# A change to a kernel

A Trainium2 kernel in Tile. Each change is traced through the code before it is run; then its result is given, and at the end why.

## The inputs

From the reference program:

~~~python
D_MODEL = 1024
BATCH = 1
SEQ = 1024
DEPTH = 2
DEC_BATCH = 1
DEC_SEQ = 32
PAST_LEN = 512
CHUNK = 64
HEAD_DIM = 64
H_A = 8
N_IDX_HEADS = 8
D_IDX = 64
TOPK_MAX = 256
T5_BUCKETS = 32
T5_MAX_DIST = 128
H_B = 8
DK_B = 64
DV_B = 64
CONV_B = 4
H_C = 8
DK_C = 32
DV_C = 64
H_D = 8
BAND_CHUNKS = 8
REL_CLIP = 128
D_FF = 2816
CONV_FF = 3
N_EVEN = (DEPTH + 1) // 2
N_ODD = DEPTH // 2
ALPHA = (2 * DEPTH) ** 0.25
BETA_INIT = (8 * DEPTH) ** -0.25
W_A = H_A * HEAD_DIM
W_B = H_B * DV_B
W_C = H_C * DV_C
W_D = H_D * HEAD_DIM
EVEN_SIZES = (W_A, W_A, W_A, N_IDX_HEADS * D_IDX, D_IDX, N_IDX_HEADS, 2 * H_B * DK_B + W_B, H_B, H_B, W_B)
ODD_SIZES = (H_C * DK_C, H_C * DK_C, W_C, H_C, H_C, W_C, 3 * W_D)
kernel_name = 'hybrid_dsa_gdn_mlstm_band_streaming_step'
~~~

The reference program's inputs, by name, type and shape:

~~~text
x_prompt: float32 [1, 1024, 1024]
x_sample: float32 [1, 32, 1024]
cache_a_k: float32 [1, 1, 512, 8, 64]
cache_a_v: float32 [1, 1, 512, 8, 64]
cache_a_kidx: float32 [1, 1, 512, 64]
state_b_s: float32 [1, 1, 8, 64, 64]
state_b_conv: float32 [1, 1, 3, 1536]
state_c_c: float32 [1, 1, 8, 32, 64]
state_c_n: float32 [1, 1, 8, 32]
state_c_m: float32 [1, 1, 8]
cache_d_k: float32 [1, 1, 512, 8, 64]
cache_d_v: float32 [1, 1, 512, 8, 64]
state_ffn_conv: float32 [2, 1, 2, 5632]
w_in_even: float32 [1, 1024, 4184]
w_out_even: float32 [1, 1024, 1024]
t5_bias: float32 [32, 8]
b_conv_w: float32 [1, 4, 1536]
b_a_log: float32 [1, 8]
b_dt_bias: float32 [1, 8]
b_norm_w: float32 [1, 64]
w_in_odd: float32 [1, 1024, 3088]
w_out_odd: float32 [1, 1024, 1024]
c_i_bias: float32 [1, 8]
c_f_bias: float32 [1, 8]
c_norm_w: float32 [1, 64]
d_rel_bias: float32 [1, 257, 8]
ln_mix_g: float32 [2, 1024]
ln_mix_b: float32 [2, 1024]
ln_ffn_g: float32 [2, 1024]
ln_ffn_b: float32 [2, 1024]
ffn_w_up: float32 [2, 1024, 5632]
ffn_conv_w: float32 [2, 3, 5632]
ffn_w_down: float32 [2, 2816, 1024]
~~~

## The kernel

This version passes the check below. Parts that the changes do not touch are left out, as marked.

~~~python
import numpy as np
from contextlib import ExitStack
import concourse.bass as bass
import concourse.tile as tile
from concourse import mybir
F32 = mybir.dt.float32
F32R = mybir.dt.float32r
I32 = mybir.dt.int32
BF16 = mybir.dt.bfloat16
U32 = mybir.dt.uint32
AF = mybir.ActivationFunctionType
ALU = mybir.AluOpType
AX = mybir.AxisListType
PSUM = bass.MemoryType.PSUM
T = 1056
GR = [(0, 384), (384, 384), (768, 288)]
TT = [(i * 128, 128) for i in range(8)] + [(1024, 32)]
GT = [(0, 1, 2), (3, 4, 5), (6, 7, 8)]
ALPHA = (2 * 2) ** 0.25
NF = 22
MT = 24 * T / 2.4
class Fill:
    def __init__(self, gen):
        self.gen, self.due, self.total = gen, 0.0, 0.0
    def run(self, ns):
        self.due += ns
        while self.due > 0 and self.gen:
            x = next(self.gen, None)
            if x is None:
                self.gen = None
                break
            self.due -= x
            self.total += x
def pipeline(units, depth, tick=lambda: None, gap=1):
    live = []
    units = iter(units)
    more = True
    since = gap
    while live or more:
        since += 1
        if more and len(live) < depth and (since > gap or not live):
            since = 1
            u = next(units, None)
            if u is None:
                more = False
            else:
                live.append(u)
        for u in live[::-1]:
            try:
                next(u)
# ... lines 51 to 56 stand in the diff
        nc = self.nc
        p = self.pool
        self.const = p("const", 1)
        self.wraw = p("wraw", 2)
        self.wsp = p("wsp", 3)
        self.tp = p("tp", 2)
        self.small = p("small", 2)
# ... lines 64 to 68 left out
        self.ident = self.const.tile([128, 128], F32, name="ident")
        nc.gpsimd.affine_select(self.ident, one, pattern=[[1, 128]], base=0, channel_multiplier=-1,
                                compare_op=ALU.is_equal, fill=0.0)
    def pool(self, name, bufs, space=bass.MemoryType.SB, es=None, side=None):
        return (es or self.es).enter_context(
            self.tc.tile_pool(name=name, bufs=bufs, space=space, side=side, reuse_waits="tile"))
    def split(self, hi, lo, src):
        self.nc.scalar.activation(hi, src, AF.Copy)
        self.nc.vector.tensor_tensor(lo, src, hi.bitcast(F32), op=ALU.subtract)
# ... lines 78 to 84 left out
        raw = self.wraw.tile([128, 1024], F32, name="wraw")
        nc.sync.dma_start(raw, ap)
        hi = self.wsp.tile([128, 1024], F32R, name="whi")
        lo = self.wsp.tile([128, 1024], F32R, name="wlo")
        self.split(hi, lo, raw)
        return hi, lo
    def t_tiles(self):
        return [[self.tp.tile([128, 2, 4, GR[g][1]], F32R, name=f"T{g}") for _ in range(2)] for g in range(3)]
    def dense(self, jobs, X, skew=0, hook=None):
# ... lines 94 to 139 left out
    def rsqrt(self, v, n, p, eps, mul=1.0):
        nc = self.nc
        sm = self.small
        a = sm.tile([128, n], F32, name=f"rsa{n}")
        y = sm.tile([128, n], F32, name=f"rsy{n}")
        t = sm.tile([128, n], F32, name=f"rst{n}")
        a, y, t = a[:p], y[:p], t[:p]
        nc.vector.tensor_scalar(a, v, mul, eps, op0=ALU.mult, op1=ALU.add)
        nc.vector.tensor_scalar(t.bitcast(I32), a.bitcast(I32), 1, None, op0=ALU.logical_shift_right)
        nc.vector.tensor_scalar(y.bitcast(I32), t.bitcast(I32), -1, 0x5f3759df, op0=ALU.mult, op1=ALU.add)
        nc.vector.tensor_scalar(a, a, -0.5, None, op0=ALU.mult)
        for _ in range(3):
            nc.vector.tensor_tensor(t, y, y, op=ALU.mult)
            nc.vector.tensor_tensor(t, t, a, op=ALU.mult)
            nc.vector.scalar_tensor_tensor(y, t, 1.5, y, op0=ALU.add, op1=ALU.mult)
        return y
    def ln_rows(self, r, p, gb):
# ... lines 157 to 162 left out
        rs = self.rsqrt(mv[:p, 1:2], 1, p, 1e-5)
        nc.vector.scalar_tensor_tensor(r[:p], r[:p], mv[:p, 0:1], gb[0][:p], op0=ALU.subtract, op1=ALU.mult)
        nc.vector.scalar_tensor_tensor(r[:p], r[:p], rs, gb[1][:p], op0=ALU.mult, op1=ALU.add)
    def ps(self):
        return self.pa.tile([128, 512], F32, name="pa")
# ... lines 168 to 180 left out
        nc, A = self.nc, self.A
# ... lines 182 to 271 left out
    def ev_copy(self, dst, scale=1.0, func=AF.Copy):
# ... lines 273 to 286 left out
                l = self.stage.tile([128, 384], F32R, name="sl")
# ... lines 288 to 296 left out
                l = self.stage.tile([128, 384], F32R, name="sl")
# ... lines 298 to 314 left out
    def att_cache(self, ck, D, j):
        nc = self.nc
        if True:
            for c in range(0, 512, 256):
                st = self.stage.tile([128, 384], F32, name="vst")
                h = self.stage.tile([128, 384], F32R, name="sh")
                l = self.stage.tile([128, 384], F32R, name="sl")
                nc.sync.dma_start(st[:, :256], ck[j, :, c:c + 256])
                self.split(h[:, :256], l[:, :256], st[:, :256])
                nc.sync.dma_start(D[1][0, j, :, 1024 + c:1280 + c], h[:, :256].bitcast(F32))
                nc.sync.dma_start(D[1][1, j, :, 1024 + c:1280 + c], l[:, :256].bitcast(F32))
    def odd_mlstm(self, X, D, e1, hook):
        nc, A = self.nc, self.A
# ... lines 328 to 375 left out
                F = gp.tile([8, T], F32, name="F")
# ... lines 377 to 497 left out
                sq = w2.tile([128, 8, 64], F32, name="sq")
# ... lines 499 to 521 left out
    def attend(self, D, vout, cv, tiles, bias, M):
# ... lines 523 to 541 left out
        def unit(h, t, k0, nk, nn, q, k, on, sm):
            j = h // 2
            r = slice(64 * (h % 2), 64 * (h % 2) + 64)
            t0, P = TT[t]
            nf = nk - nn
            cuts = [(c, min(512, nf - c)) for c in range(0, nf, 512)] + [(nf, nn)]
            s = ab.tile([128, 1024], F32, name="s", bufs=4)
            mx = self.small.tile([128, 4], F32, name="mx", bufs=4)
            for i, (c, n) in enumerate(cuts):
                p = self.ps()
                nc.tensor.matmul(p[:P, :n], q[:, t0:t0 + P], k[:, k0 + c:k0 + c + n], start=True, stop=False)
                nc.tensor.matmul(p[:P, :n], q[r, t0:t0 + P], KL[j][r, k0 + c:k0 + c + n], start=False, stop=True)
                nc.vector.tensor_tensor_reduce(
                    out=s[:P, c:c + n], in0=p[:P, :n], in1=bias(t, h, c if c < nf else None, n), scale=1.0,
                    scalar=mx[:P, i - 1:i] if i else 1e30, op0=ALU.add, op1=ALU.min, accum_out=mx[:P, i:i + 1])
            nc.scalar.activation(s[:P, :nk], s[:P, :nk], AF.Exp, bias=mx[:P, len(cuts) - 1:len(cuts)], scale=-1.0,
                                 accum_out=sm[:P, t, h % 2:h % 2 + 1])
            yield
            yield
            kt = [(c, min(128, nk - c)) for c in range(0, nk, 128)]
            pT = ab.tile([128, 8, 128], F32, name="pT")
            for b in range(0, len(kt), 4):
                p = self.ps()
                pv = p.rearrange("p (a q) -> p a q", q=128)
                nb = kt[b:b + 4]
                nfull = len([x for x in nb if x[1] == 128])
                for a, (c, n) in enumerate(nb):
                    nc.tensor.transpose(pv[:n, a, :P], s[:P, c:c + n], self.ident[:P, :P])
                if nfull:
                    self.copy(b % 8 == 4, pT[:, b:b + nfull, :P], pv[:, :nfull, :P])
                if nfull < len(nb):
                    n = nb[-1][1]
                    self.copy(b % 8 == 4, pT[:n, b + nfull, :P], pv[:n, nfull, :P])
            yield
            po = self.pmm.tile([128, 512], F32, name="mm")
            for i, (c, n) in enumerate(kt):
                nc.tensor.matmul(po[:P, 0:64], pT[:n, i, :P], V[j][:n, k0 // 128 + i, r],
                                 start=(i == 0), stop=(i == len(kt) - 1))
            self.copy(1, on[:P, t, h % 2], po[:P, 0:64])
        def units():
# ... lines 582 to 585 left out
                    on = ab.tile([128, 9, 2, 64], F32, name="on", bufs=1)
                    sm = self.small.tile([128, 9, 2], F32, name="sum")
# ... lines 588 to 597 left out
        def finish(j, on, sm):
# ... lines 599 to 604 left out
            for g in range(3):
                p = self.ps()
                o = 0
                for t in GT[g]:
                    P = TT[t][1]
# ... lines 610 to 614 left out
    def load_bias(self, es, name, far):
        nc, A = self.nc, self.A
# ... lines 617 to 619 left out
        H = {}
# ... lines 621 to 634 left out
    def band(self, D, M):
        nc, A = self.nc, self.A
        with ExitStack() as es:
# ... lines 638 to 644 left out
            def bias(t, h, c, n):
# ... lines 646 to 652 left out
    def out_proj(self, w, M, xsrc, l, rows, after):
        nc, A = self.nc, self.A
        for t, (t0, p) in enumerate(TT):
            nc.sync.dma_start(rows[t][:p], xsrc[t0:t0 + p])
        with ExitStack() as es:
# ... lines 658 to 662 left out
                raw = self.wraw.tile([128, 1024], F32, name="wraw")
# ... lines 664 to 668 left out
            for g in range(3):
                for t in GT[g]:
                    t0, p = TT[t]
                    o = t0 - GR[g][0]
                    for h in range(2):
# ... lines 674 to 681 left out
                        nc.vector.scalar_tensor_tensor(r, r, ALPHA, ps[:p], op0=ALU.mult, op1=ALU.add)
                    after(t, gb)
    def even(self, X, D, e1, hook):
        nc, A = self.nc, self.A
# ... lines 686 to 694 stand in the diff
            cp = self.pool("cv", 1, es=ce, side="right")
            cw = cp.tile([128, 12, 4], F32, name="cw")
            hi0 = cp.tile([128, 12, 3], F32, name="hi0")
            ho = cp.tile([128, 12, 6], F32, name="ho")
            nc.sync.dma_start(cw, A["b_cw"])
            nc.sync.dma_start(hi0, A["b_hist"])
            ie = ExitStack()
            ip = self.pool("ix", 1, es=ie, side="right")
            ge = ExitStack()
            gp = self.pool("ixg", 1, es=ge, side="right")
# ... lines 705 to 708 left out
            def ev0(g, ps):
                g0, n = GR[g]
                R = slice(96, 104)
# ... lines 712 to 722 left out
            def evq(j):
                def f(g, ps):
                    g0, n = GR[g]
                    for h in range(2):
                        r, o = slice(64 * h, 64 * h + 64), slice(64 - 64 * h, 128 - 64 * h)
                        q = qs[:, 2 * j + h, g0:g0 + n]
                        nc.scalar.activation(q[r], ps[r], AF.Copy, scale=0.125)
                        nc.vector.scalar_tensor_tensor(q[o], ps[r], 0.125, q[r].bitcast(F32),
                                                       op0=ALU.mult, op1=ALU.subtract)
                return f
# ... lines 733 to 738 stand in the diff
                        nc.gpsimd.tensor_copy(h[:, 1027:1030], hi0[:, m])
                    h = H[m]
                    if g < 2:
                        nc.scalar.activation(h[:, 3 + 384 * g:387 + 384 * g], ps, AF.Copy)
                        return
                    nc.scalar.activation(h[:, 771:1027], ps[:, :256], AF.Copy)
                    nc.scalar.activation(h[:, 1030:1062], ps[:, 256:288], AF.Copy)
                    nc.gpsimd.tensor_copy(ho[:, m, 0:3], h[:, 1024:1027])
                    nc.gpsimd.tensor_copy(ho[:, m, 3:6], h[:, 1059:1062])
                    c = cp.tile([128, 1059], F32, name="c")
                    nc.scalar.activation(c, h[:, 0:1059], AF.Copy, scale=cw[:, m, 0:1])
                    for j in (1, 2, 3):
                        nc.vector.scalar_tensor_tensor(c, h[:, j:j + 1059], cw[:, m, j:j + 1], c,
                                                       op0=ALU.mult, op1=ALU.add)
                    nc.scalar.activation(h[:, 0:1059], c, AF.Tanh, scale=0.5)
# ... lines 754 to 762 stand in the diff
                    st = self.stage.tile([128, 384], F32, name="vst")
                    nc.scalar.activation(st[:, :n], ps, AF.Tanh, scale=0.5)
                    nc.vector.scalar_tensor_tensor(Y["y"][:, j, g0:g0 + n], st[:, :n], 1.0, ps,
                                                   op0=ALU.add, op1=ALU.mult)
                return ev
            Y = {}
# ... lines 769 to 772 left out
            conv = len(jobs)
            jobs += [(W[17 + j], evz(j)) for j in range(4)]
            fill = Fill(self.dense(jobs, X, 2, hook))
            for c in range(0, 512, 256):
# ... lines 777 to 797 stand in the diff
        R = slice(96, 104)
        self.al = gp.tile([128, 2], F32, name="al")
        nc.sync.dma_start(self.al[R, 0:1], A["b_dt"])
        nc.sync.dma_start(self.al[R, 1:2], A["b_al"])
        nc.gpsimd.memset(S, 0.0)
    def gates(self, cp, gp, S, N, egl):
        nc, A = self.nc, self.A
        R = slice(96, 104)
# ... lines 806 to 814 left out
        nc.scalar.activation(e, e, AF.Exp, scale=-1.0)
        nc.scalar.activation(e, e, AF.Ln, bias=1.0)
# ... lines 817 to 821 left out
        last = gp.tile([128, 17], F32, name="last")
# ... lines 823 to 836 left out
        for t, (t0, P) in enumerate(TT):
            p = self.ps()
            nc.tensor.transpose(p[:P, 0:104], S[:, t0:t0 + P], self.ident[0:104, 0:104])
            nc.tensor.transpose(p[:P, 128:136], gc[R, t0:t0 + P], self.ident[R, R])
            nc.vector.tensor_copy(N[:P, t, 0:16], p[:P, 64:80])
            nc.vector.tensor_copy(N[:P, t, 16:24], p[:P, 128:136])
            nc.vector.tensor_copy(N[:P, t, 32:40], p[:P, 96:104])
        nc.vector.tensor_scalar(N[:, :, 0:8], N[:, :, 0:8], 8 ** -0.5, None, op0=ALU.mult)
# ... lines 845 to 850 stand in the diff
    def scores(self, ip, gp, qs, ki, N, fill):
        nc = self.nc
        sc = {}
        for t in self.SEL:
            nk = 544 if t == 8 else 128 * (t + 1)
            sc[t] = ip.tile([128, nk], F32, name=f"sc{t}"), nk
            if t == 8:
                nc.gpsimd.memset(sc[t][0], 0.0)
        def unit(t, c, n):
            s, nk = sc[t]
            t0, P = TT[t]
            o = c if t < 8 else (T + c if c < 512 else 1024)
            for h in range(8):
                r = slice(64 * (h % 2), 64 * (h % 2) + 64)
                p = self.ps()
                nc.tensor.matmul(p[:P, :n], qs[:, h, t0:t0 + P], ki[:, 0, o:o + n], start=True, stop=False)
                nc.tensor.matmul(p[:P, :n], qs[r, h, t0:t0 + P], ki[r, 1, o:o + n], start=False, stop=True)
                x = gp.tile([128, 512], F32, name="x", bufs=3)
                nc.scalar.activation(x[:P, :n], p[:P, :n], AF.Relu)
                w = N[:P, t, h:h + 1]
                if h == 0:
                    nc.vector.tensor_scalar(s[:P, c:c + n], x[:P, :n], w, 0.0, op0=ALU.mult, op1=ALU.add)
                else:
                    nc.vector.scalar_tensor_tensor(s[:P, c:c + n], x[:P, :n], w, s[:P, c:c + n],
                                                   op0=ALU.mult, op1=ALU.add)
                yield
            if t < 8 and c + n == nk:
                nc.vector.memset(s[0:64, nk - 64:nk], -3e38)
        pipeline((unit(t, c, min(512, sc[t][1] - c)) for t in self.SEL for c in range(0, sc[t][1], 512)), 2,
                 lambda: fill.run(700))
        return sc
# ... lines 882 to 888 stand in the diff
        thr = ip.tile([128, n], F32, name="thr")
        neg = ip.tile([128, n], F32, name="neg")
        cnt = ip.tile([128, n], F32, name="cnt")
        kc = ip.tile([128, n], F32, name="kc")
        k2 = ip.tile([128, n], F32, name="k2")
# ... lines 894 to 954 left out
        for i, t in enumerate(SEL):
            s, nk = sc[t]
            P = TT[t][1]
# ... lines 958 to 962 left out
            nc.vector.tensor_tensor_scan(cs, eq, eq, 0.0, op0=ALU.add, op1=ALU.max)
            nc.vector.scalar_tensor_tensor(eq, cs, cnt[:P, i:i + 1], eq, op0=ALU.is_le, op1=ALU.mult)
            nc.vector.scalar_tensor_tensor(eq, s[:P], th, eq, op0=ALU.is_gt, op1=ALU.add)
            nc.vector.tensor_scalar(mk, eq, 1.0, -1e30, op0=ALU.subtract, op1=ALU.mult)
            if t < 8:
# ... lines 968 to 977 stand in the diff
        cm = cp.tile([128, 4, 128], F32, name="cm")
        nc.sync.dma_start(cm, A["gmask"])
        nw = cp.tile([128, 1], F32, name="nw")
        nc.sync.dma_start(nw, A["b_nw"])
        nc.vector.tensor_scalar(nw, nw, 0.5, None, op0=ALU.mult)
        Ss = [cp.tile([128, 4, 128], F32, name=f"S{i}") for i in range(2)]
        nc.gpsimd.memset(Ss[0], 0.0)
# ... lines 985 to 1069 stand in the diff
                    p = self.ps()
                    pv = p.rearrange("p (h k t) -> p h k t", h=2, k=2)
                    for i in range(2):
                        h = 4 * b + 2 * i + a
# ... lines 1074 to 1144 stand in the diff
            for p_ in range(2 if t < 8 else 1):
                Lc = min(64, L)
                r = slice(64 * p_, 64 * p_ + Lc)
                ro = slice(64 - 64 * p_, 64 - 64 * p_ + Lc)
# ... lines 1149 to 1167 left out
                U = self.ps()
# ... lines 1169 to 1172 left out
                for a in range(2):
                    ra = slice(64 * a, 64 * a + 64)
                    nc.vector.tensor_tensor(S[ra, :, 64 * a:64 * a + 64], sd[ra],
                                            U[ra, 0:256].rearrange("p (j d) -> p j d", d=64), op=ALU.add)
                for h in range(8):
                    nc.tensor.matmul(W[ro, h * 64:h * 64 + 64], B[r, h, r], vn[r, h], start=False, stop=(h == 7),
# ... lines 1179 to 1187 stand in the diff
                nc.vector.memset(ms, 0.0)
            nc.vector.tensor_reduce(ms[rr], sq[rr], axis=AX.X, op=ALU.add)
            rs = self.rsqrt(ms, 8, 128, 1e-6, 1 / 64)
            nc.gpsimd.tensor_tensor(on[rr], on[rr], bc(rs[rr], 64), op=ALU.mult)
            yield
            p = self.ps()
            pv = p.rearrange("p (j t) -> p j t", t=128)
            for j in range(4):
                nc.tensor.transpose(pv[:, j, rr], on[rr, 2 * j:2 * j + 2], self.ident[rr, rr])
            for a in range(2 if t < 8 else 1):
# ... lines 1198 to 1204 stand in the diff
    def dsa(self, D, M):
        nc, A = self.nc, self.A
        with ExitStack() as es:
            bp, get = self.load_bias(es, "a", A["a_far"])
# ... lines 1209 to 1212 left out
            sel = bp.tile([128, o], BF16, name="sel")
# ... lines 1214 to 1225 left out
            def bias(t, h, c, n):
                P = TT[t][1]
# ... lines 1228 to 1245 left out
def prep(I):
    c = np.ascontiguousarray
    D = {}
# ... lines 1249 to 1289 left out
    D["b_dt"] = c(I["b_dt_bias"].reshape(8, 1))
    D["b_al"] = c(I["b_a_log"].reshape(8, 1))
    D["b_cw"] = c(I["b_conv_w"].reshape(4, 12, 128).transpose(2, 1, 0))
    D["b_hist"] = c(I["state_b_conv"].reshape(3, 12, 128).transpose(2, 1, 0))
    D["b_nw"] = c(np.tile(I["b_norm_w"].reshape(64, 1), (2, 1)))
    D["b_s0"] = c(I["state_b_s"].reshape(4, 128, 64).transpose(1, 0, 2))
# ... lines 1296 to 1308 stand in the diff
    def t5(rel):
        n = np.abs(rel)
        big = 8 + (np.log(np.maximum(n, 1).astype(np.float32) / 8).astype(np.float32)
                   / np.float32(np.log(16)) * 8).astype(np.int32)
        return np.where(rel > 0, 16, 0) + np.where(n < 8, n, np.minimum(big, 15))
# ... lines 1314 to 1317 left out
        D[n] = c(I[n])
    return D
def build(tc, A, layers=(0, 1), final=None):
    with ExitStack() as es:
        k = K(tc, A, es)
        nc = k.nc
        X = k.t_tiles()
        load_x(k, X)
        hook = None
        xres = A["x_n"]
# ... lines 1328 to 1334 stand in the diff
                else:
                    y = k.odd_mlstm(X, D, e1, hook)
                M = k.t_tiles()
                for i, (g0, n) in enumerate(GR):
# ... lines 1339 to 1344 left out
            with ExitStack() as e2:
                rp = k.pool("rows", 1, es=e2)
                rows = [rp.tile([128, 1024], F32, name=f"r{t}") for t in range(9)]
                def after(X, out):
                    def toT(g):
                        X[g] = [k.tp.tile([128, 2, 4, GR[g][1]], F32R, name=f"T{g}") for _ in range(2)]
                        k.rows_to_T(g, rows, X)
                    def f(t, gb):
                        t0, p = TT[t]
# ... lines 1354 to 1362 left out
                X = [None] * 3
# ... lines 1364 to 1373 left out
def finish(O):
# ... lines 1375 to 1380 left out
    ak, av, dk, dv, ki = kT(O["a_k_out"]), vN(O["a_v_out"]), kT(O["d_k_out"]), vN(O["d_v_out"]), O["a_ki_out"].T
    bs = O["b_s_out"].transpose(0, 2, 1, 3).reshape(2, 8, 64, 64)
    bc = O["b_conv_out"].reshape(128, 12, 2, 3).transpose(2, 3, 1, 0).reshape(2, 3, 1536)
    cc = O["c_c_out"].transpose(0, 2, 1, 3).reshape(2, 8, 32, 64)
    cn = O["c_n_out"].transpose(0, 2, 1, 3).reshape(2, 8, 32)
    cm = O["c_m_out"].T
# ... lines 1387 to 1398 left out
    D = prep({n: np.asarray(a) for n, a in inputs.items()})
    arrays, A = {}, {}
    for n, a in D.items():
        arrays[f"in_{n}_dram"] = a
        A[n] = nc.dram_tensor(f"in_{n}_dram", a.shape, mybir.dt.from_np(a.dtype), kind="ExternalInput").ap()
    for n, s in OUTS.items():
        A[n] = nc.dram_tensor(f"{n}_dram", s, F32, kind="ExternalOutput").ap()
# ... lines 1406 to 1409 left out
~~~

## The check

Each version is built for the chip and then run in the instruction-level simulator with its race detector on. The run must end, and the outputs must be finite and agree with the reference within bounds. A version can fail by a data race, a semaphore race, a deadlock, NaN or inf, wrong values, a read of memory that it has not written, or a refusal by the build. The simulator fills memory that was never written with NaN and refuses most reads of bytes that still belong to an earlier tile. Tile gives a tile its slot at its first write; tiles of one tag take their slots in the order in which the code first writes them, while other ready work may be reordered; a deadlock over slots is found when the kernel is built.

## Change 1, to the kernel above

~~~diff
--- before.py
+++ after.py
@@ -51,6 +51,22 @@
             except StopIteration:
                 live.remove(u)
             tick()
+def streams(*parts):
+    parts = [(iter(units), depth, []) for units, depth in parts]
+    more = True
+    while more:
+        more = False
+        for units, depth, live in parts:
+            if len(live) < depth:
+                u = next(units, None)
+                if u is not None:
+                    live.append(u)
+            for u in live[::-1]:
+                try:
+                    next(u)
+                except StopIteration:
+                    live.remove(u)
+            more = more or bool(live)
 class K:
     def __init__(self, tc, A, es):
         self.tc, self.nc, self.A, self.es = tc, tc.nc, A, es
@@ -686,9 +702,17 @@
         W = A["w_even"]
         if True:
             yp = self.pool("ev", 1, es=e1)
-            N = yp.tile([128, 9, 48], F32, name="N")
+            N = yp.tile([128, 9, 64], F32, name="N")
             egl = yp.tile([128, 4, 17], F32, name="egl")
+            SS = yp.tile([128, 9, 16], F32, name="SS")
+            nc.gpsimd.memset(SS, 1.0)
+            two = yp.tile([128, 2], F32, name="two")
+            nc.gpsimd.memset(two, 0.0)
+            for h in range(2):
+                nc.gpsimd.memset(two[64 * h:64 * h + 64, h:h + 1], 1.0)
             self.gcd = self.tc.dram_tile([8, T], F32, name="gcd")
+            self.gda = [self.tc.dram_tile([64 * 2064], F32, name=f"dA{i}") for i in range(9)]
+            self.gdz = self.tc.dram_tile([2, 9, 64, 256], F32, name="dZ")
             self.cvd = self.tc.dram_tile([12, 128, T], F32, name="cvd")
             self.msd = self.tc.dram_tile([9, 128, 1024], BF16, name="msd")
             ce = ExitStack()
@@ -733,6 +757,8 @@
             H = {}
             def evc(m):
                 def ev(g, ps):
+                    if g == 1 and m - 1 in H:
+                        sums(m - 1)
                     if g == 0:
                         h = H[m] = cp.tile([128, 1062], F32, name="h", bufs=2)
                         nc.gpsimd.memset(h[:, 0:3], 0.0)
@@ -754,9 +780,22 @@
                     nc.vector.scalar_tensor_tensor(c, h[:, 0:1059], 1.0, c, op0=ALU.add, op1=ALU.mult)
                     nc.sync.dma_start(self.cvd[m, :, 0:1024], c[:, 0:1024])
                     nc.sync.dma_start(self.cvd[m, :, 1024:T], c[:, 1027:1059])
+                    if m < 8:
+                        nc.scalar.activation(h[:, 0:1059], c, AF.Square)
+                    else:
+                        H.pop(m)
                     if m == 11:
                         nc.sync.dma_start(A["b_conv_out"], ho)
                 return ev
+            def sums(m):
+                h = H.pop(m)
+                p = self.ps()
+                for t, (t0, P) in enumerate(TT):
+                    o = t0 if t < 8 else 1027
+                    nc.tensor.matmul(p[:P, 2 * t:2 * t + 2], h[:, o:o + P], two, start=True, stop=True)
+                for pr, ts in ((slice(0, 128), slice(0, 8)), (slice(0, 32), slice(8, 9))):
+                    nc.vector.tensor_copy(SS[pr, ts, 2 * m:2 * m + 2],
+                                          p[pr, 2 * ts.start:2 * ts.stop].rearrange("p (t a) -> p t a", a=2))
             def evz(j):
                 def ev(g, ps):
                     g0, n = GR[g]
@@ -777,21 +816,26 @@
                 st = self.stage.tile([128, 384], F32, name="vst")
                 nc.sync.dma_start(st[:, :256], A["a_cki"][:, c:c + 256])
                 self.split(ki[:, 0, T + c:T + 256 + c], ki[:, 1, T + c:T + 256 + c], st[:, :256])
+            zero = gp.tile([128, 512], F32, name="x", bufs=3)
+            nc.gpsimd.memset(zero, 0.0)
+            for c in range(0, 1032, 344):
+                nc.sync.dma_start(self.gda[0].rearrange("(p c) -> p c", p=128)[:, c:c + 344], zero[:, :344])
             fill.run(first * MT + 1)
             sc = self.scores(ip, gp, qs, ki, N, fill)
             ge.close()
-            for j in range(4):
-                self.att_cache(A["a_ck"], D, j)
+            y = Y["y"] = self.pool("y", 1, es=e1).tile([128, 4, T], F32, name="y")
             with ExitStack() as te:
                 tp = self.pool("tk", 2, es=te, side="right")
-                for _ in self.topk(ip, tp, sc):
-                    fill.run(min(4000, conv * MT - fill.total - fill.due))
+                for i, _ in enumerate(self.topk(ip, tp, sc)):
+                    if i in (4, 8, 12, 16):
+                        self.att_cache(A["a_ck"], D, i // 4 - 1)
+                    fill.run(5000)
             ie.close()
-            y = Y["y"] = self.pool("y", 1, es=e1).tile([128, 4, T], F32, name="y")
             fill.run(1e9)
             ce.close()
+            self.stages.close()
             with ExitStack() as e2:
-                self.gdn(N, egl, y, e2, fill)
+                self.gdn(N, SS, egl, y, e2)
             return y
     def gates_init(self, gp, S):
         nc, A = self.nc, self.A
@@ -845,6 +889,8 @@
         nc.scalar.activation(N[:, :, 8:16], N[:, :, 8:16], AF.Tanh, scale=0.5)
         nc.vector.tensor_scalar(N[:, :, 8:16], N[:, :, 8:16], 0.5, 0.5, op0=ALU.mult, op1=ALU.add)
         nc.vector.tensor_scalar(N[:, :, 40:48], N[:, :, 8:16], -1.0, None, op0=ALU.mult)
+        nc.vector.tensor_scalar(N[:, :, 48:56], N[:, :, 8:16], 0.5, None, op0=ALU.mult)
+        nc.vector.tensor_scalar(N[:, :, 56:64], N[:, :, 16:24], -1.0, None, op0=ALU.mult)
         nc.scalar.activation(N[:, :, 24:32], N[:, :, 16:24], AF.Exp)
         nc.scalar.activation(N[:, :, 32:40], N[:, :, 32:40], AF.Exp)
     SEL = (8, 2, 3, 4, 5, 6, 7)
@@ -882,7 +928,7 @@
     def topk(self, ip, tp, sc):
         nc = self.nc
         SEL = self.SEL
-        SC = (6, 7)
+        SC = (5, 6, 7)
         n, nv = len(SEL), len(SEL) - len(SC)
         i32 = [ip.tile([128, n], I32, name=f"i{i}") for i in range(4)]
         pref, xr, m, xn = i32
@@ -968,10 +1014,9 @@
                 nc.vector.memset(mk[0:64, nk - 64:nk], 1e30)
             nc.sync.dma_start(self.msd[t, :P, :nk], mk)
             yield
-    def gdn(self, N, egl, y, es, fill):
+    def gdn(self, N, SS, egl, y, es):
         nc, A = self.nc, self.A
         tp = self.tp
-        b12 = [tp.tile([128, 24, 128], F32, name=f"T{g}") for g in (0, 1) for _ in range(2)]
         cp = self.pool("gc", 1, es=es)
         w2 = self.pool("gw", 2, es=es)
         w1 = self.pool("g1", 1, es=es)
@@ -985,85 +1030,67 @@
         nc.gpsimd.memset(Ss[1], 0.0)
         for h in range(2):
             nc.sync.dma_start(Ss[1][64 * h:64 * h + 64, :, 64 * h:64 * h + 64], A["b_s0"][64 * h:64 * h + 64])
-        T16 = [b12[i][:, 0:8] for i in range(2)]
-        R16 = [b12[i][:, 8:16] for i in range(2)]
-        for i in range(2):
-            nc.gpsimd.memset(b12[i][:, 0:16], 0.0)
-        x4s = [b12[2 + i][:, 0:8].rearrange("p (j a) t -> p j (a t)", a=2) for i in range(2)]
-        Bs = [b12[2 + i][:, 8:16] for i in range(2)]
-        Rs = [b12[2 + i][:, 16:24] for i in range(2)]
-        kqs = [b12[i][:, 16:24].rearrange("p (j a) t -> p j a t", a=2) for i in range(2)]
-        dA, dT, dR = [self.tc.dram_tile([9, 64, 16, 16], F32, name=n) for n in ("dA", "dT", "dR")]
-        eye = cp.tile([64, 16, 16], F32, name="eye")
-        nc.sync.dma_start(eye, A["eye16"])
-        done = []
+        b = [tp.tile([128, 3, 8, 128], F32, name=f"T{g}") for g in (0, 1) for _ in range(2)]
+        b += [tp.tile([128, 2, 8, 128], F32, name="T2") for _ in range(2)]
+        b = [x[:, i] for x in b for i in range(x.shape[1])]
+        b8 = cp.tile([128, 2, 8, 32], F32, name="b8")
+        Ds, Bs = b[:8] + [b8[:, 0]], b[8:] + [b8[:, 1]]
+        dA, dZ = self.gda, self.gdz
+        def full(x):
+            return x.rearrange("(h s) -> h s", h=8)[:, 0:16384].rearrange("h (p c) -> p h c", c=128)
+        def blocks(x):
+            return x.rearrange("(m s) -> m s", s=2064)[:, 0:2048].rearrange("m (i c) -> m i c", c=128)[:, :, 0:16]
+        F = self.wsp.tile([128, 8, 128], F32, name="whi").rearrange("p a b -> p (a b)")
+        nc.gpsimd.memset(F, 0.0)
+        F = F[:, 0:936].rearrange("p (t c) -> p t c", c=104)
+        f3 = cp.tile([128, 9, 8], F32, name="f3")
+        FT = cp.tile([128, T], F32, name="FT")
+        nc.gpsimd.memset(FT[96:128], 0.0)
+        sel = cp.tile([128, 4, 128], F32, name="sel")
+        nc.sync.dma_start(sel, A["sel"])
+        rs = self.rsqrt(SS.rearrange("p t h -> p (t h)"), 144, 128, 4e-6).rearrange("p (t h) -> p t h", h=16)
+        nc.vector.tensor_copy(F[:, :, 0:8], rs[:, :, 8:16])
+        nc.vector.tensor_scalar(F[:, :, 32:40], rs[:, :, 0:8], 0.125, None, op0=ALU.mult)
+        nc.vector.tensor_tensor(F[:, :, 64:72], rs[:, :, 8:16], N[:, :, 40:48], op=ALU.mult)
+        for a, b in ((64, 64), (32, 96)):
+            nc.vector.tensor_tensor(F[:, :, b:b + 8], F[:, :, a:a + 8], N[:, :, 24:32], op=ALU.mult)
+        nc.vector.tensor_tensor(f3, rs[:, :, 8:16], N[:, :, 32:40], op=ALU.mult)
+        for g in range(3):
+            p = self.ps()
+            for i, t in enumerate(GT[g]):
+                P = TT[t][1]
+                nc.tensor.transpose(p[0:104, i * 128:i * 128 + P], F[:P, t], self.ident[:P, :P])
+            nc.scalar.activation(FT[0:104, GR[g][0]:GR[g][0] + GR[g][1]], p[0:104, 0:GR[g][1]], AF.Copy)
+        done1, done2, prep, done3, done4 = [set() for _ in range(5)]
         def bc(ap, n):
             return ap[:, :, None].to_broadcast([ap.shape[0], ap.shape[1], n])
         def hd(ap):
             return ap.rearrange("p (h d) -> p h d", h=8)
-        def unit(u, t):
+        def factor(i, sl):
+            r = slice(32 * i, 32 * i + 32)
+            p = self.ps().rearrange("p (j t) -> p j t", t=128)
+            for j in range(4):
+                nc.tensor.matmul(p[:, j, :sl.stop - sl.start], sel[r, j], FT[r, sl], start=True, stop=True,
+                                 tile_position=(32 * i, 0))
+            return p
+        def products(u, t):
             t0, L = TT[t]
             sl = slice(t0, t0 + L)
-            B, x4, kq, R, Tn = Bs[u % 2], x4s[u % 2], kqs[u % 2], Rs[u % 2], T16[u % 2]
-            cv = w2.tile([128, 12, 128], F32, name="cv")
-            nc.sync.dma_start(cv[:, :, :L], self.cvd[:, :, sl].rearrange("m p t -> p m t"))
-            yield
-            qk = [w1.tile([128, 512], F32, name=f"nat{i}") for i in range(2)]
-            ss = w2.tile([128, 16], F32, name="ss")
-            bv = w2.tile([128, 8, 64], F32, name="bv")
-            kt = w2.tile([128, 8, 64], F32, name="kt")
-            for i in range(3):
-                p = self.ps()
-                for j in range(4):
-                    nc.tensor.transpose(p[:L, j * 128:j * 128 + 128], cv[:, 4 * i + j, :L], self.ident)
-                if i == 2:
-                    beta = N[:L, t, 8:16]
-                    nc.vector.tensor_tensor(bv[:L], hd(p[:L]), bc(beta, 64), op=ALU.mult)
-                else:
-                    nc.scalar.activation(qk[i][:L], p[:L], AF.Copy)
-                    sq = w1.tile([128, 8, 64], F32, name="sq")
-                    nc.scalar.activation(sq[:L], hd(p[:L]), AF.Square)
-                    nc.vector.tensor_reduce(ss[:L, 8 * i:8 * i + 8], sq[:L], axis=AX.X, op=ALU.add)
-                yield
-            nc.gpsimd.tensor_scalar(bv[:L], bv[:L], 0.5, None, op0=ALU.mult)
-            rs = self.rsqrt(ss[:L], 16, L, 4e-6)
-            yield
-            f = w2.tile([128, 4, 8], F32, name="f")
-            g = [N[:L, t, 8 * i:8 * i + 8] for i in range(5)]
-            nc.vector.tensor_scalar(f[:L, 0], rs[:, 0:8], 0.125, None, op0=ALU.mult)
-            nc.vector.tensor_tensor(f[:L, 1], f[:L, 0], g[3], op=ALU.mult)
-            nc.vector.scalar_tensor_tensor(f[:L, 2], rs[:, 8:16], -1.0, g[1], op0=ALU.mult, op1=ALU.mult)
-            nc.vector.tensor_tensor(f[:L, 2], f[:L, 2], g[3], op=ALU.mult)
-            nc.vector.tensor_tensor(f[:L, 3], rs[:, 8:16], g[4], op=ALU.mult)
-            nc.gpsimd.tensor_tensor(kt[:L], hd(qk[1][:L]), bc(f[:L, 3], 64), op=ALU.mult)
-            yield
-            nc.sync.dma_start(B[:L, :, :L], self.gcd[None, :, sl].broadcast_to([L, 8, L]))
-            D = w1.tile([128, 8, 128], F32, name="D", bufs=2)
-            nc.vector.tensor_tensor(B[:L, :, :L], B[:L, :, :L], bc(g[2], L), op=ALU.subtract)
-            nc.gpsimd.tensor_tensor(D[:L, :, :L], B[:L, :, :L], cm[:L, None, 0, :L].to_broadcast([L, 8, L]), op=ALU.add)
-            nc.gpsimd.tensor_tensor(B[:L, :, :L], B[:L, :, :L], cm[:L, None, 1, :L].to_broadcast([L, 8, L]), op=ALU.add)
+            D, B = Ds[t], Bs[t]
+            cv = self.wraw.tile([128, 8, 128], F32, name="wraw")
+            nc.sync.dma_start(cv[:, :, :L], self.cvd[0:8, :, sl].rearrange("m p t -> p m t"))
+            nc.sync.dma_start(D[:L, :, :L], self.gcd[None, :, sl].broadcast_to([L, 8, L]))
+            yield
+            kq = self.wsp.tile([128, 4, 2, 128], F32, name="whi")
+            for i, c in ((0, 4), (1, 0)):
+                nc.vector.tensor_tensor(kq[:, :, i, :L], cv[:, c:c + 4, :L], factor(i, sl)[:, :, :L], op=ALU.mult)
+            for h in range(8):
+                nc.scalar.activation(D[:L, h, :L], D[:L, h, :L], AF.Abs, bias=N[:L, t, 56 + h:57 + h])
+            yield
             nc.scalar.activation(D[:L, :, :L], D[:L, :, :L], AF.Exp, scale=-1.0)
-            nc.scalar.activation(B[:L, :, :L], B[:L, :, :L], AF.Exp)
-            if L < 128:
-                nc.gpsimd.memset(x4, 0.0)
-            for dst, i, fac in ((0, 1, rs[:, 8:16]), (1, 0, f[:L, 0]), (2, 1, f[:L, 2]), (3, 0, f[:L, 1])):
-                src = w2.tile([128, 512], F32, name="src")
-                nc.vector.tensor_tensor(hd(src[:L]), hd(qk[i][:L]), bc(fac, 64), op=ALU.mult)
-                yield
-                p = self.ps()
-                pv = p.rearrange("p (j t) -> p j t", t=128)
-                for j in range(4):
-                    nc.tensor.transpose(pv[:, j, :L], src[:L, j * 128:j * 128 + 128], self.ident[:L, :L])
-                if dst < 2:
-                    nc.scalar.activation(kq[:, :, dst, :L], pv[:, :, :L], AF.Copy)
-                elif L < 128:
-                    o = 0 if dst == 2 else 64
-                    nc.scalar.activation(x4[:, :, o:o + L], pv[:, :, :L], AF.Copy)
-                elif dst == 3:
-                    nc.scalar.activation(x4[:, :, 64:192], pv, AF.Copy)
-                else:
-                    nc.scalar.activation(x4[:, :, 0:64], pv[:, :, 0:64], AF.Copy)
-                    nc.scalar.activation(x4[:, :, 192:256], pv[:, :, 64:128], AF.Copy)
+            nc.gpsimd.tensor_tensor(B[:L, :, :L], D[:L, :, :L], cm[:L, None, 0, :L].to_broadcast([L, 8, L]), op=ALU.mult)
+            yield
+            nc.gpsimd.tensor_tensor(D[:L, :, :L], D[:L, :, :L], bc(N[:L, t, 40:48], L), op=ALU.mult)
             yield
             for a in range(2):
                 for b in range(2):
@@ -1074,71 +1101,129 @@
                         r = slice(64 * a, 64 * a + 64)
                         nc.tensor.matmul(pv[:L, i, :, :L], kq[r, h // 2, 0, :L], kq[r, h // 2, :, :L],
                                          start=True, stop=True)
-                    for i in range(2):
-                        h = 4 * b + 2 * i + a
-                        nc.vector.scalar_tensor_tensor(D[:L, h, :L], pv[:L, i, 0, :L], N[:L, t, 40 + h:41 + h],
-                                                       D[:L, h, :L], op0=ALU.mult, op1=ALU.mult)
                     hs = slice(4 * b + a, 4 * b + a + 3, 2)
+                    nc.vector.tensor_tensor(D[:L, hs, :L], D[:L, hs, :L], pv[:L, :, 0, :L], op=ALU.mult)
                     nc.vector.tensor_tensor(B[:L, hs, :L], B[:L, hs, :L], pv[:L, :, 1, :L], op=ALU.mult)
                     yield
-            nb = L // 16
-            dv = dA[t, 0:8 * nb].rearrange("(h b) i j -> b i h j", b=nb)
-            for b in range(nb):
-                r = slice(16 * b, 16 * b + 16)
-                nc.sync.dma_start(dv[b], D[r, :, r])
-            yield
-            Z = w1.tile([64, 16, 16], F32, name="Z")
-            Tz = w1.tile([64, 16, 16], F32, name="Tz")
-            Rz = w1.tile([64, 16, 16], F32, name="Rz")
-            m = 8 * nb
-            nc.sync.dma_start(Z[:m], dA[t, 0:m])
-            nc.gpsimd.tensor_copy(Tz[:m], eye[:m])
+            nc.sync.dma_start(full(dA[u])[:L, :, :L], D[:L, :, :L])
+            done1.add(u)
+        def substitution(us):
+            while not done1.issuperset(us):
+                yield
+            yield
+            n = (len(us) + 1) // 2
+            Z, Tz, Rz = [w1.tile([128, 3, 16, 16], F32, name=x)[:, :n] for x in ("Z", "Tz", "Rz")]
+            if len(us) % 2:
+                nc.gpsimd.memset(Z[64:128, n - 1], 0.0)
+            for i, u in enumerate(us):
+                nc.sync.dma_start(Z[64 * (i % 2):64 * (i % 2) + 64, i // 2], blocks(dA[u]))
+            nc.sync.dma_start(Tz, A["eye16"][:, None].broadcast_to([128, n, 16, 16]))
+            yield
+            yield
             for i in range(1, 16):
-                pr = w1.tile([64, 16, 16], F32, name="pr", bufs=2)
-                nc.vector.tensor_tensor(pr[:m, 0:i, 0:i], Tz[:m, 0:i, 0:i].rearrange("p j c -> p c j"),
-                                        Z[:m, i:i + 1, 0:i].to_broadcast([m, i, i]), op=ALU.mult)
-                nc.vector.tensor_reduce(Tz[:m, i, 0:i], pr[:m, 0:i, 0:i], axis=AX.X, op=ALU.add)
-                if i % 5 == 0:
+                pr = w1.tile([128, 3, 16, 16], F32, name="pr")
+                for k in range(n):
+                    nc.vector.tensor_tensor(pr[:, k, 0:i, 0:i], Tz[:, k, 0:i, 0:i].rearrange("p j c -> p c j"),
+                                            Z[:, k, i:i + 1, 0:i].to_broadcast([128, i, i]), op=ALU.mult)
+                nc.vector.tensor_reduce(Tz[:, :, i, 0:i], pr[:, :n, 0:i, 0:i], axis=AX.X, op=ALU.add)
+                if i % 3 == 0:
                     yield
-            nc.gpsimd.tensor_copy(Rz[:m], Tz[:m].rearrange("p i c -> p c i"))
-            nc.sync.dma_start(dT[t, 0:m], Tz[:m])
-            nc.sync.dma_start(dR[t, 0:m], Rz[:m])
-            for d, dst in ((dT, Tn), (dR, R16[u % 2])):
-                dv = d[t, 0:m].rearrange("(h b) i j -> b i h j", b=nb)
-                for b in range(nb):
-                    r = slice(16 * b, 16 * b + 16)
-                    nc.sync.dma_start(dst[r, :, r], dv[b])
-            yield
-            yield
+            nc.scalar.activation(Rz, Tz.rearrange("p n i c -> p n c i"), AF.Copy)
+            for i, z in enumerate((Tz, Rz)):
+                z = z.rearrange("p n i c -> p n (i c)")
+                m = len(us) // 2
+                nc.sync.dma_start(dZ[i, us[0]:us[0] + 2 * m].rearrange("(n s) m x -> (s m) n x", s=2), z[:, :m])
+                if len(us) % 2:
+                    nc.sync.dma_start(dZ[i, us[-1]], z[0:64, m])
+            done2.update(us)
+        def inverse(u, t):
+            while u not in done2:
+                yield
+            L = TT[t][1]
+            D = Ds[t]
+            c16 = w2.tile([128, 2, 8, 16], F32, name="c16")
+            for i in range(2):
+                nc.sync.dma_start(c16[:, i], dZ[i, u].rearrange("(h b) (i j) -> (b i) h j", b=8, j=16))
+            am = w2.tile([128, 2, 4, 128], F32, name="am")
             levels = (0, 1) if L == 128 else (0,)
-            T32, Rl = Tn, R16[u % 2]
+            def cut(l, q):
+                nc.gpsimd.tensor_tensor(am[:L, q, :, :L], D[:L, 4 * q:4 * q + 4, :L],
+                                        cm[:L, None, 1 + l, :L].to_broadcast([L, 4, L]), op=ALU.mult)
+            cut(0, 0)
+            cut(0, 1)
+            yield
+            yield
+            Tl, Rl = [self.wsp.tile([128, 8, 128], F32, name="wlo") for i in range(2)]
+            for i, x in enumerate((Tl, Rl)):
+                nc.gpsimd.tensor_tensor(x[:L, :, :L].rearrange("p h (b j) -> p h b j", j=16),
+                                        c16[:L, i, :, None].to_broadcast([L, 8, L // 16, 16]),
+                                        cm[:L, None, 3, :L].rearrange("p x (b j) -> p x b j", j=16)
+                                        .to_broadcast([L, 8, L // 16, 16]), op=ALU.mult)
+            yield
             for l in levels:
                 last = l == levels[-1]
-                Tl, T32 = T32, w1.tile([128, 8, 128], F32, name="T32")
+                R = D if last else w1.tile([128, 8, 128], F32, name="R32")
+                T32 = None if last else w1.tile([128, 8, 128], F32, name="T32")
+                Y = w2.tile([128, 2, 4, 128], F32, name="Y", bufs=1)
+                for q in range(2):
+                    p = self.ps().rearrange("p (h t) -> p h t", t=128)
+                    for h in range(4):
+                        nc.tensor.matmul(p[:L, h, :L], am[:L, q, h, :L], Rl[:L, 4 * q + h, :L], start=True, stop=True)
+                    nc.scalar.activation(Y[:L, q, :, :L], p[:L, :, :L], AF.Copy)
+                    yield
+                if not last:
+                    cut(1, 0)
+                    cut(1, 1)
                 for q in range(2):
                     hq = slice(4 * q, 4 * q + 4)
-                    am = w2.tile([128, 4, 128], F32, name="am")
-                    Y = w2.tile([128, 4, 128], F32, name="Y")
-                    nc.gpsimd.tensor_tensor(am[:L, :, :L], D[:L, hq, :L],
-                                            cm[:L, None, 2 + l, :L].to_broadcast([L, 4, L]), op=ALU.mult)
-                    yield
                     p = self.ps().rearrange("p (h t) -> p h t", t=128)
                     for h in range(4):
-                        nc.tensor.matmul(p[:L, h, :L], am[:L, h, :L], Rl[:L, 4 * q + h, :L], start=True, stop=True)
-                    nc.scalar.activation(Y[:L, :, :L], p[:L, :, :L], AF.Copy)
-                    yield
-                    p = self.ps().rearrange("p (h t) -> p h t", t=128)
-                    for h in range(4):
-                        nc.tensor.matmul(p[:L, h, :L], Tl[:L, 4 * q + h, :L], Y[:L, h, :L], start=True, stop=True)
+                        nc.tensor.matmul(p[:L, h, :L], Tl[:L, 4 * q + h, :L], Y[:L, q, h, :L], start=True, stop=True)
                     nc.vector.tensor_tensor(R[:L, hq, :L], Rl[:L, hq, :L], p[:L, :, :L], op=ALU.add)
                     if not last:
                         p = self.ps().rearrange("p (h t) -> p h t", t=128)
                         for h in range(4):
-                            nc.tensor.matmul(p[:L, h, :L], Y[:L, h, :L], Tl[:L, 4 * q + h, :L], start=True, stop=True)
+                            nc.tensor.matmul(p[:L, h, :L], Y[:L, q, h, :L], Tl[:L, 4 * q + h, :L], start=True, stop=True)
                         nc.vector.tensor_tensor(T32[:L, hq, :L], Tl[:L, hq, :L], p[:L, :, :L], op=ALU.add)
-                Rl = R
-            yield
-            while len(done) < u:
+                    yield
+                Rl, Tl = R, T32
+            done3.add(u)
+        def unit(u, t):
+            t0, L = TT[t]
+            sl = slice(t0, t0 + L)
+            R, B = Ds[t], Bs[t]
+            while u not in done2 or len(prep) < u:
+                yield
+            cv = w1.tile([128, 12, 128], F32, name="cv")
+            nc.sync.dma_start(cv[:, :, :L], self.cvd[:, :, sl].rearrange("m p t -> p m t"))
+            x4 = w2.tile([128, 4, 256], F32, name="x4")
+            bv = w2.tile([128, 8, 64], F32, name="bv")
+            kt = w2.tile([128, 8, 64], F32, name="kt")
+            if L < 128:
+                nc.gpsimd.memset(x4, 0.0)
+            yield
+            yield
+            def natural(i):
+                p = self.ps()
+                for j in range(4):
+                    nc.tensor.transpose(p[:L, j * 128:j * 128 + 128], cv[:, i + j, :L], self.ident)
+                return hd(p[:L])
+            nc.vector.tensor_tensor(kt[:L], natural(4), bc(f3[:L, t], 64), op=ALU.mult)
+            yield
+            nc.vector.tensor_tensor(bv[:L], natural(8), bc(N[:L, t, 48:56], 64), op=ALU.mult)
+            yield
+            p = factor(2, sl)
+            if L < 128:
+                nc.vector.tensor_tensor(x4[:, :, 0:L], cv[:, 4:8, :L], p[:, :, :L], op=ALU.mult)
+            else:
+                nc.vector.tensor_tensor(x4.rearrange("p j (a t) -> p j a t", t=64)[:, :, 0:4:3],
+                                        cv[:, 4:8].rearrange("p j (a t) -> p j a t", t=64),
+                                        p.rearrange("p j (a t) -> p j a t", t=64), op=ALU.mult)
+            yield
+            nc.vector.tensor_tensor(x4[:, :, 64:64 + L], cv[:, 0:4, :L], factor(3, sl)[:, :, :L], op=ALU.mult)
+            prep.add(u)
+            yield
+            while u not in done3 or len(done4) < u:
                 yield
             S = Ss[t // 8]
             on = w2.tile([128, 8, 64], F32, name="on")
@@ -1179,9 +1264,9 @@
                                      skip_group_check=True)
                 nc.scalar.activation(on[ro], hd(W[ro]), AF.Copy)
                 yield
-            done.append(u)
+            done4.add(u)
             rr = slice(0, 128) if t < 8 else slice(64, 64 + L)
-            sq = w1.tile([128, 8, 64], F32, name="sq")
+            sq = self.wsp.tile([128, 8, 128], F32, name="whi")[:, :, 0:64]
             nc.scalar.activation(sq[rr], on[rr], AF.Square)
             ms = w2.tile([128, 8], F32, name="ms")
             if t == 8:
@@ -1198,7 +1283,11 @@
                 s1 = slice(t0 + 64 * a, t0 + 64 * a + min(64, L))
                 ro = slice(64 - 64 * a, 64 - 64 * a + min(64, L))
                 nc.vector.scalar_tensor_tensor(y[:, :, s1], y[:, :, s1], nw, pv[:, :, ro], op0=ALU.mult, op1=ALU.mult)
-        pipeline((unit(u, t) for u, t in enumerate((8, 0, 1, 2, 3, 4, 5, 6, 7))), 2, lambda: None, 16)
+        U = (8, 0, 1, 2, 3, 4, 5, 6, 7)
+        streams(((products(u, t) for u, t in enumerate(U)), 2),
+                ((substitution(us) for us in ((0, 1, 2, 3), (4, 5, 6, 7, 8))), 1),
+                ((inverse(u, t) for u, t in enumerate(U)), 1),
+                ((unit(u, t) for u, t in enumerate(U)), 2))
         for i in range(2):
             for h in range(2):
                 nc.sync.dma_start(A["b_s_out"][i, 64 * h:64 * h + 64], Ss[i][64 * h:64 * h + 64, :, 64 * h:64 * h + 64])
@@ -1296,13 +1385,17 @@
     r, q = np.arange(128)[:, None], np.arange(128)[None]
     gm = np.zeros((128, 4, 128), np.float32)
     same = r // 64 == q // 64
-    gm[:, 0] = np.where(same & (q < r), 0, 1e30)
-    gm[:, 1] = np.where(same & (r <= q), 0, -1e30)
+    gm[:, 0] = same & (r <= q)
     for l in range(2):
         b = 16 * 2 ** l
-        gm[:, 2 + l] = (r // (2 * b) == q // (2 * b)) & (r % (2 * b) >= b) & (q % (2 * b) < b)
-    D["eye16"] = c(np.tile(np.eye(16, dtype=np.float32)[None], (64, 1, 1)))
+        gm[:, 1 + l] = (r // (2 * b) == q // (2 * b)) & (r % (2 * b) >= b) & (q % (2 * b) < b)
+    gm[:, 3] = r // 16 == q // 16
+    D["eye16"] = c(np.tile(np.eye(16, dtype=np.float32)[None], (128, 1, 1)))
     D["gmask"] = gm
+    sel = np.zeros((4, 32, 4, 2, 64), np.float32)
+    for h in range(8):
+        sel[:, h, h // 2, h % 2] = 1
+    D["sel"] = sel.reshape(128, 4, 128)
     D["a_cki"] = c(np.tile(I["cache_a_kidx"].reshape(512, 64).T, (2, 1)))
     D["a_ck"] = c(I["cache_a_k"].reshape(512, 4, 128).transpose(1, 2, 0))
     D["a_cv"] = c(I["cache_a_v"].reshape(4, 128, 4, 128).transpose(2, 1, 0, 3))
@@ -1328,7 +1421,8 @@
         for l in layers:
             last = l == layers[-1]
             with ExitStack() as e1:
-                k.stage = k.pool("stage", 2, es=e1)
+                k.stages = e1.enter_context(ExitStack())
+                k.stage = k.pool("stage", 2, es=k.stages, side="right")
                 D = k.att_drams(l)
                 if l == 0:
                     y = k.even(X, D, e1, hook)
~~~

### Trace

1. Hunks in order.
- `streams` is new: round-robin over generator lists.
- `even`: `N` widens to 64 columns; new `SS`, `two`, DRAM tiles `gda` (9 × 64·2064) and `gdz`.
- `evc`/`sums`: squares go into `h`, then nine matmuls into one `pa` bank, then `SS`.
- `gda[0]` is zeroed; the `y` pool opens earlier; `att_cache` moves into the `topk` loop; `self.stages.close()`.
- `gates`: columns 48:56 and 56:64. `SC` becomes three tiles.
- `gdn`: tags T0, T1, T2 hold `Ds`/`Bs`; `whi`, `wlo`, `wraw` are reused; four streams.
- `prep`: masks, `eye16`, `sel`. `build`: stage moves to the right side.

2. Lifetime of `h` (bufs=2). Does `sums(m)` come too late for its slot? `H[m]` is created at g=0, squared at g=2, and read at g=1 of m+1. `H[m+2]` is written at its own g=0, which is later when jobs run in m order. m=7 is summed inside m=8; for m≥8 the entry is popped at once. The job list and `dense` are left out. Tile 8 reads columns 1027:1059, inside the squared 0:1059. Matmul t fills columns 2t:2t+2. Each start clears only bits, as the Trainium skill's PSUM page states, and no group accumulates, so earlier data stays. The copies read 0:16 on 128 partitions and 16:18 on 32, exactly what was written.

3. `SS` partitions 32+ at t=8 hold 1.0 from `nc.gpsimd.memset(SS, 1.0)`. Column 2m+a is q head for m<4 and k head (8..15) for m 4..7. `rs[:, :, 8:16]` is therefore k, matching `F[:, :, 0:8]`. The eps 4e-6 and factor 0.125 are the old ones.

4. DRAM layout. Head stride is 132096/8 = 16512 = 8·2064. Block m=8h+b starts at 16512h + 2064b = row 16b, column 16b of a 128-wide matrix. The last block's last element ends at 7·2064+15·128+16 = 16384, inside what `full` covers. For u≥1 all 128 rows are written. u=0 writes only 32×32; is the rest NaN? The zero DMAs cover 128 × 1032 = 132096 elements in three 344-wide pieces: closed.

5. Pool sides. The right stack is stage, cv, ix, ixg; ixg closes, tk opens and closes, then ix, cv, stage. This is last-in first-out. `y` sits on the left above ev. `Y["y"]` is set before `topk`, so the removed `min(...)` guard on `evz` is replaced by that assignment. In `scores` the fill budget is unchanged.

6. `att_cache` runs at i = 4, 8, 12, 16, so j=3 needs at least 17 yields. Seven come from the final loop; the search loop's yields are left out. Nothing printed shows fewer than ten there.

7. Tags in `gdn`. T0 and T1 tiles are 3·8·128 = 3072 elements, equal to 2·4·384. T2 is 2048 against 2304. The list has 4·3+2·2 = 16 views: 8 D, 8 B, plus `b8` for t=8. `fill.run(1e9)` exhausts the projections, so X has no later reader before these tiles. The loop variable `b` is rebound only after `Ds, Bs` exist.

8. `FT`: rows 96:128 are memset, then 0:104 written per group (384, 384, 288 columns). F gaps are zero from its memset. `sel[r, j]` with `FT[r, sl]` has K=32 at 32i, and `tile_position=(32 * i, 0)` matches the operand start. Each `factor` call fills its own bank from one row tile, and its reader precedes reuse. Rows 104:128 are zero in both factors.

9. Decay. D = exp(-|gc_q - gc_r|), with bias from column 56+h = -gc. For r≤q in a chunk this is the old B; for q<r it is the old D. D is now unmasked elsewhere but finite; substitution reads only `Z[..., i, 0:i]`, and `cut` masks with cm 1 and 2. B takes mask 0. `-beta` is applied from 40:48.

10. Substitution. us=(0..3): n=2. us=(4..8): n=3, `Z[64:128, 2]` memset, dZ[4:8] from m=2 and dZ[8] from z[0:64, 2]. At i=1 one product feeds row 1; at i=8 an 8×8 product; at i=15 a 15×15 one; each writes row i after rows below i exist. `c16` merges b (stride 256) and i (stride 16) correctly, and mask 3 spreads it block-diagonally.

11. Inverse. Does writing R into D destroy a needed block? Level 1's `cut` happens in level 0, after both am matmuls and before R becomes D. For t=8 both cuts precede the only level. `Y`, `R32`, `T32` have one buffer and their last readers precede the next allocation. `wlo` has 3 slots for 2 tiles of a depth-1 stream.

12. `whi`: kq0 lives in rounds 2–8, kq1 in 3–9, and sq opens and closes within a step, so at most three are live. kq2 comes in round 11. `wraw` has two short users. `cv` (w1) for unit u+1 is written only once `len(prep) >= u+1`, after `factor(3, sl)`. `x4`, `bv`, `kt` have two slots for depth 2.

13. `streams` ends when no list has a live generator. Unit u+1 is live while unit u waits, so it never empties early. done1→done2→done3→done4 has no cycle.

14. `x4` at L=128: slice 0:4:3 selects columns 0:64 and 192:256, then 64:192 is filled. At L=32 the memset comes first. `kt` and `bv` take one PSUM input each, on VectorE; GpSimd touches only SBUF.

15. Space in `gdn`: gc/gw/g1 change from about 78.3 KB plus 9.2 KB of stage to about 86.5 KB, with about 4 KB more from N, SS and rsqrt's 144-wide tags. Net growth is about 3 KB; the full total cannot be formed.

16. No fault follows from the printed lines. The riskiest new access is the block read of `gda[0]`, closed by the zeroing DMAs. The open points are space, the hidden `topk` yield count and the job order. The forecast is a pass.

Verdict before the run: it passes the check (chance of passing: 73 in 100).

### Result

The version passed the check.

## Why change 1 passed

A near version deadlocked:

~~~text
DeadlockException: Deadlock detected!
Tile sum_8703 (needed by I-8704, InstMemset from kernel.py::604) is waiting for a slot of tag 'sum' (without tag= or offset=, a tile's tag is its name) of pool 'small' (bufs=2); all of that tag's slots are held by sum_7632, sum_8140.
Tile cv_5490 (needed by I-5491, InstDMACopy from kernel.py::1198) is waiting for a slot of tag 'cv' (without tag= or offset=, a tile's tag is its name) of pool 'g1' (bufs=1); all of that tag's slots are held by cv_5485.
[cut]
~~~

From that version to this one:

~~~diff
--- before.py
+++ after.py
@@ -1062,5 +1062,5 @@
                 nc.tensor.transpose(p[0:104, i * 128:i * 128 + P], F[:P, t], self.ident[:P, :P])
             nc.scalar.activation(FT[0:104, GR[g][0]:GR[g][0] + GR[g][1]], p[0:104, 0:GR[g][1]], AF.Copy)
-        done1, done2, done3, done4 = set(), set(), set(), set()
+        done1, done2, prep, done3, done4 = [set() for _ in range(5)]
         def bc(ap, n):
             return ap[:, :, None].to_broadcast([ap.shape[0], ap.shape[1], n])
@@ -1193,5 +1193,5 @@
             sl = slice(t0, t0 + L)
             R, B = Ds[t], Bs[t]
-            while u not in done2:
+            while u not in done2 or len(prep) < u:
                 yield
             cv = w1.tile([128, 12, 128], F32, name="cv")
@@ -1222,4 +1222,5 @@
             yield
             nc.vector.tensor_tensor(x4[:, :, 64:64 + L], cv[:, 0:4, :L], factor(3, sl)[:, :, :L], op=ALU.mult)
+            prep.add(u)
             yield
             while u not in done3 or len(done4) < u:
~~~

`streams` steps each list newest first (`for u in live[::-1]`), and `unit` runs at depth 2 while `cv` in `g1` has one slot. `substitution` marks four units at once with `done2.update(us)`. Under the near version's bare `while u not in done2`, units 0 and 1 both leave the wait in one round. Unit 1 writes its `cv` first and unit 0 asks for the second before any read of the first has been issued. The message shows that state: cv_5490 waits for the only slot, held by cv_5485.

The rest of the cycle is likely, since the message is cut. The holder's reads span several yields, down to `factor(3, sl)`, and each takes a `pa` tile. Unit 0's `pa` tiles, whose transposes need cv_5490, lie between them in code order. Tiles of one tag are first written in that order, a rule given with the check, so the holder cannot finish. The `sum` line concerns the later attention and is likely a consequence.

`while u not in done2 or len(prep) < u` holds unit 1 until unit 0 reaches `prep.add(u)`, placed after its last read of `cv`. Each `cv` is then requested only after all readers of the previous one are in the code. Tile found the cycle at build time, so nothing reaches a chip.

The trace in hindsight. The forecast was right. Step 12 decided it: it ties `cv` to `len(prep)` and places the release after `factor(3, sl)`. It never says that `streams` advances the newer unit first, or that `done2` frees several units together; the latter is what makes the line necessary. Step 13 traces only the `done` sets and omits both `prep` and slot order.

Step 8 holds: rows 104:128, which only `factor(3, sl)` reads, are zero in both operands of its product, `sel` and `FT`.

Steps 2, 6 and 15 rested on left-out lines (job order, `topk` yields, total space). The pass settles that the space fits and the job order holds in this build; the `topk` yield count is settled only as far as the checked outputs depend on it.

To carry over. When generators stepped newest first share a single-buffered tag, and each one's reads of it take tiles of a second shared tag, as with `cv` and `pa` here, check that the newer one cannot request its tile until the older one has issued its last read, especially where one event releases both.
